# A change to a kernel

A Trainium2 kernel in Tile. Each change is traced through the code before it is run; then its result is given, and at the end why.

## The inputs

From the reference program:

~~~python
D_MODEL = 1024
BATCH = 1
SEQ = 512
DEPTH = 2
MEM_LEN = 256
EPS = 1e-6
NEG_INF = -1e30
FORCE_SCORE = 1e4
CONV_CH = 512
CONV_WIDTH = 31
NSA_HEADS = 8
NSA_KV_GROUPS = 2
NSA_HEAD_DIM = 64
CMP_BLOCK = 32
CMP_STRIDE = 16
CMP_HIDDEN = 256
SLC_BLOCK = 64
N_SELECT = 16
WINDOW = 512
NSA_QBLOCK = 64
MLA_HEADS = 4
Q_RANK = 384
KV_RANK = 256
QK_NOPE = 128
QK_ROPE = 64
V_DIM = 128
ROPE_THETA = 10000.0
ATTN_QBLOCK = 128
REL_BUCKETS = 32
REL_MAX_DIST = 128
XATTN_HEADS = 4
XATTN_HEAD_DIM = 128
FFN_HIDDEN = -(-8 * D_MODEL // (3 * 256)) * 256
IN_SIZES = (2 * CONV_CH, NSA_HEADS * NSA_HEAD_DIM, 6 * NSA_KV_GROUPS * NSA_HEAD_DIM, 3 * NSA_HEADS, Q_RANK, KV_RANK, QK_ROPE, 3 * D_MODEL)
IN_COLS = 2 * CONV_CH + NSA_HEADS * NSA_HEAD_DIM + 6 * NSA_KV_GROUPS * NSA_HEAD_DIM + 3 * NSA_HEADS + Q_RANK + KV_RANK + QK_ROPE + 3 * D_MODEL
kernel_name = 'hybrid_conformer_nsa_mla_block'
~~~

The reference program's inputs, by name, type and shape:

~~~text
x: float32 [1, 512, 1024]
mem: float32 [1, 256, 1024]
positions: int32 [1, 512]
rel_bias: float32 [32, 8]
norm_mix: float32 [2, 1024]
norm_xattn: float32 [2, 1024]
norm_mem: float32 [2, 1024]
norm_ffn: float32 [2, 1024]
norm_final: float32 [1024]
w_in: float32 [2, 1024, 6104]
conv_w: float32 [2, 31, 512]
conv_b: float32 [2, 512]
conv_ln_g: float32 [2, 512]
conv_ln_b: float32 [2, 512]
w_branch_conv: float32 [2, 512, 1024]
cmp_pos_k: float32 [2, 32, 64]
cmp_w1_k: float32 [2, 2048, 256]
cmp_b1_k: float32 [2, 256]
cmp_w2_k: float32 [2, 256, 64]
cmp_pos_v: float32 [2, 32, 64]
cmp_w1_v: float32 [2, 2048, 256]
cmp_b1_v: float32 [2, 256]
cmp_w2_v: float32 [2, 256, 64]
w_branch_nsa: float32 [2, 512, 1024]
mla_norm_q: float32 [2, 384]
mla_norm_kv: float32 [2, 256]
w_uq: float32 [2, 384, 768]
w_ukv: float32 [2, 256, 1024]
w_branch_mla: float32 [2, 512, 1024]
w_out: float32 [2, 1024, 1024]
w_xq: float32 [2, 1024, 512]
w_xkv: float32 [2, 1024, 1024]
w_xo: float32 [2, 512, 1024]
w_gate_up: float32 [2, 1024, 5632]
w_down: float32 [2, 2816, 1024]
~~~

## The kernel

This version passes the check below. Parts that the changes do not touch are left out, as marked.

~~~python
import math
from contextlib import ExitStack, nullcontext
from functools import partial
from itertools import chain, cycle, islice, product as pairs
import concourse.bass as bass
import concourse.tile as tile
from concourse import mybir
from concourse._compat import with_exitstack
F32 = mybir.dt.float32
F32R = mybir.dt.float32r
I32 = mybir.dt.int32
AF = mybir.ActivationFunctionType
OP = mybir.AluOpType
PSUM = bass.MemoryType.PSUM
DRAM = bass.MemoryType.DRAM
L = 2
T = 512
D = 1024
NT = T // 128
KD = D // 128
MEM = 256
EPS = 1e-6
NEG = -1e30
CH = 512
TAPS = 31
HEADS = 8
NCMP = 31
FFN = 2816
NBIAS = 640
Z_A, Z_B, Z_Q = 0, 512, 1024
Z_KC, Z_VC, Z_KS, Z_VS, Z_KW, Z_VW = 1536, 1664, 1792, 1920, 2048, 2176
Z_G, Z_CQ, Z_CKV, Z_KR = 2304, 2328, 2712, 2968
Z_M = 3032
def pieces(value, bits, n):
    out = []
    for _ in range(n - 1):
        e = math.frexp(value)[1]
        step = 2.0 ** (e - bits)
        part = math.floor(value / step) * step
        out.append(part)
        value -= part
    return out + [value]
@with_exitstack
def kernel_body(ctx, tc, x, mem, positions, rel_bias, norm_mix, norm_xattn, norm_mem, norm_ffn, norm_final,
# ... lines 45 to 50 left out
    low = ctx.enter_context(tc.tile_pool(name="low", bufs=1))
    cst = ctx.enter_context(tc.tile_pool(name="cst", bufs=1))
    sb = ctx.enter_context(tc.tile_pool(name="sb", bufs=1))
    odd = ctx.enter_context(tc.tile_pool(name="odd", bufs=1))
    ps = ctx.enter_context(tc.tile_pool(name="ps", bufs=1, space=PSUM))
    dr = ctx.enter_context(tc.tile_pool(name="dr", bufs=1, space=DRAM))
    BUFS = {"op": 36, "P": 6, "PTh": 2, "PTl": 2, "raw": 2, "wh": 3, "wl": 3, "o8": 1, "u": 2, "ca": 4, "BT": 2,
            "st": 16, "st2": 8, "gB": 1, "vec": 1, "kc": 1, "vc": 1, "g24": 1, "rst": 1, "vT": 1, "gm": 2}
    PBUFS = {"mm": 3, "pv": 1, "s": 2, "t": 2}
    ODD = {"u", "st2", "vT", "g24", "rst"}
    def new(tag, shape=(128, 512), dt=F32, name=None):
        return (odd if tag in ODD else sb).tile(list(shape), dt, name=name or tag, tag=tag, bufs=BUFS[tag])
    def bank(tag, name=None):
        return ps.tile([128, 512], F32, name=name or f"ps_{tag}", tag=tag, bufs=PBUFS[tag])
    def f(ap):
        return ap.bitcast(F32)
    end = object()
    def mm3(o, lh, ll, rh, rl, start, stop):
        nc.tensor.matmul(o, lh, rh, start=start, stop=False)
        nc.tensor.matmul(o, lh, rl, start=False, stop=False)
        tick(nc.tensor.matmul(o, ll, rh, start=False, stop=stop))
    def hilo(hi, lo, src, scale=None):
        if scale is None:
            nc.scalar.copy(hi, src)
            nc.vector.tensor_tensor(lo, src, f(hi), op=OP.subtract)
        else:
            nc.scalar.activation(hi, src, AF.Copy, scale=scale)
            nc.vector.scalar_tensor_tensor(lo, src, scale, f(hi), op0=OP.mult, op1=OP.subtract)
    def load(parts):
        raw = new("raw", (128, 2048))
        for view, src in parts(raw):
            nc.sync.dma_start(view, src)
        return raw
    def unit(src, shape):
        n = math.prod(shape)
        h = new("wh", (128, 1024), F32R)
        l = new("wl", (128, 1024), F32R)
        names = " ".join("abc"[:len(shape)])
        kw = dict(zip("abc", shape))
        hv = h[:, :n].rearrange(f"p ({names}) -> p {names}", **kw) if len(shape) > 1 else h[:, :n]
        lv = l[:, :n].rearrange(f"p ({names}) -> p {names}", **kw) if len(shape) > 1 else l[:, :n]
        hilo(hv, lv, src)
        return hv, lv
    def fm_blocks(w, cols, kt):
        per = 2048 // (kt * 128)
        for i in range(0, len(cols), per):
            c = cols[i:i + per]
            n = len(c)
            def parts(raw):
                rv = raw[:, :kt * n * 128].rearrange("p (k c) -> p k c", k=kt)
                j = 0
                while j < n:
                    e = j + 1
                    while e < n and c[e] == c[e - 1] + 128:
                        e += 1
                    yield (rv[:, :, j * 128:e * 128],
                           w[:, c[j]:c[j] + (e - j) * 128].rearrange("(k p) c -> p k c", p=128))
                    j = e
            raw = load(parts)
            rv = raw[:, :kt * n * 128].rearrange("p (k c) -> p k c", k=kt)
            for j in range(n):
                yield unit(rv[:, :, j * 128:(j + 1) * 128], (kt, 128))
    def fm_steps(o, wu, xs, kt, cols=((0, 512),)):
        wh, wl = wu
        for c0, c1 in cols:
            for k in range(kt):
                yield
                xh, xl = xs(k)
                mm3(o[:, c0:c1], wh[:, k, :], wl[:, k, :], xh[:, c0:c1], xl[:, c0:c1], k == 0, k == kt - 1)
    def run(steps):
        for _ in steps:
            pass
    def fm_gemm(*args):
        run(fm_steps(*args))
    mhalf = low.tile([128, 8], F32, name="mhalf")
    nc.vector.memset(mhalf, -0.5)
    warm = low.tile([128, 8], F32, name="warm")
    seen = low.tile([128, 1], F32, name="seen")
# ... lines 129 to 131 left out
    pos_i = low.tile([128, NT], I32, name="pos_i")
    pos_f = low.tile([128, NT], F32, name="pos_f")
    freq = low.tile([128, 56], F32, name="freq")
    ident = cst.tile([128, 128], F32, name="ident")
    ones = cst.tile([128, 128], F32, name="ones")
# ... lines 137 to 140 left out
    xd = dr.tile([T, D], F32, name="xd")
    vd = dr.tile([HEADS, NBIAS], F32, name="vd")
    md = dr.tile([4, 128, 2 * MEM], F32, name="md")
    hTh = cst.tile([128, KD, T], F32R, name="hTh")
    hTl = cst.tile([128, KD, T], F32R, name="hTl")
    def hx(k):
        return hTh[:, k, :], hTl[:, k, :]
    def rows_bcast(src, n):
        return bass.AP(tensor=src.tensor, offset=src.offset, ap=[[0, 128], [1, n]])
    def load_gain(vec):
        g = new("gB", (128, D))
        nc.scalar.dma_start(g, rows_bcast(vec, D))
        return g
    def rstd_of(ss, n):
        r = new("st", (128, 8), name="rs")
        if n == 2:
            nc.vector.scalar_tensor_tensor(r[:, 0:1], ss[:, 0:1], EPS, ss[:, 1:2], op0=OP.add, op1=OP.add)
        else:
            nc.vector.tensor_scalar(r[:, 0:1], ss[:, 0:1], EPS, None, op0=OP.add)
        latest["power"] = nc.gpsimd.tensor_tensor(r[:, 1:2], r[:, 0:1], mhalf[:, 0:1], op=OP.pow)
        return r[:, 1:2]
    def rstd_refined(ss):
        r = new("st", (128, 8), name="rs")
        v, s, a, t, w = (r[:, i:i + 1] for i in range(5))
        nc.vector.scalar_tensor_tensor(v, ss[:, 0:1], EPS, ss[:, 1:2], op0=OP.add, op1=OP.add)
        nc.scalar.activation(s, v, AF.Sqrt)
        nc.vector.reciprocal(a, s)
        nc.vector.scalar_tensor_tensor(t, a, v, a, op0=OP.mult, op1=OP.mult)
        nc.vector.scalar_tensor_tensor(w, t, -3.0, a, op0=OP.add, op1=OP.mult)
        return w
    def square(ss, halves, hn, i):
        hn[i] = new("P", name="hn")
        nc.scalar.activation(hn[i], halves[i], AF.Square, scale=1.0 / 32.0, accum_out=ss[:, i:i + 1])
    def second_squared(halves):
        ss, hn = new("st", (128, 8), name="ss"), {}
        square(ss, halves, hn, 1)
        return ss, hn
# ... lines 178 to 190 left out
    def turn(src, n):
        tp = bank("t")
        for c in range(n):
            nc.tensor.transpose(tp[:, c * 128:(c + 1) * 128], src[:, c * 128:(c + 1) * 128], ident)
        return tp
    def norm_to_hT(halves, g, t, keep=None):
        for turned in norm_then_turn(halves, g, t, keep):
            turned(None)
    def norm_then_turn(halves, g, t, keep=None, begun=None):
        def turned(i, h, product):
            with tc.issue_after(product.ins) if product else nullcontext():
                tp = turn(h, 4).rearrange("p (k c) -> p k c", k=4)
            if keep is not None:
                for dst, k in keep[i]:
                    nc.scalar.copy(dst[:, :, t * 128:(t + 1) * 128], tp[:, k:k + dst.shape[1], :])
            hilo(hTh[:, 4 * i:4 * i + 4, t * 128:(t + 1) * 128], hTl[:, 4 * i:4 * i + 4, t * 128:(t + 1) * 128], tp)
        return [partial(turned, i, h) for i, h in enumerate(norm_rows(halves, g, begun))]
    def turn_next(turns):
        for turned in turns.pop(0) if turns else ():
            turned(latest["product"])
    def first_tokens(x, g, raws):
        keep = tc.keep_in_program_order
        factors, hn, banks, ws = {}, {}, {}, {}
        def factor(t):
            ss = new("st", (128, 8), name="ss")
            hn[t] = [new("P", name="hn") for _ in range(2)]
            for c in range(2):
                keep(nc.scalar.activation(hn[t][c], x(t)[c], AF.Square, scale=1.0 / 32.0, accum_out=ss[:, c:c + 1]))
            r = new("st", (128, 8), name="rs")
            keep(nc.vector.scalar_tensor_tensor(r[:, 0:1], ss[:, 0:1], EPS, ss[:, 1:2], op0=OP.add, op1=OP.add))
            nc.gpsimd.tensor_tensor(r[:, 1:2], r[:, 0:1], mhalf[:, 0:1], op=OP.pow)
            factors[t] = r[:, 1:2]
        def normed(t, c):
            keep(nc.vector.scalar_tensor_tensor(hn[t][c], x(t)[c], factors[t], g[:, c * 512:(c + 1) * 512],
                                                op0=OP.mult, op1=OP.mult))
        def kept_split(hi, lo, src):
            keep(nc.scalar.copy(hi, src))
            keep(nc.vector.tensor_tensor(lo, src, f(hi), op=OP.subtract))
        def turned(t, c):
            k, s = slice(4 * c, 4 * c + 4), slice(t * 128, (t + 1) * 128)
            kept_split(hTh[:, k, s], hTl[:, k, s], turn(hn[t][c], 4).rearrange("p (k c) -> p k c", k=4))
        def weights(i):
            h, lo = (new(w, (128, 1024), F32R)[:, 0:688].rearrange("p (k c) -> p k c", k=2) for w in ("wh", "wl"))
            kept_split(h, lo, raws[i // 2][:, i % 2 * 2:i % 2 * 2 + 2, :])
            return [(2 * i + j, h[:, j, :], lo[:, j, :]) for j in range(2)]
# ... lines 236 to 258 left out
    def show(name, ap, view=None):
        if dbg is not None and name in dbg:
            dst = dbg[name] if view is None else view(dbg[name])
            nc.sync.dma_start(dst, ap)
    cosT = cst.tile([128, NT, 32], F32, name="cosT")
    sinT = cst.tile([128, NT, 32], F32, name="sinT")
    nsinT = cst.tile([128, NT, 32], F32, name="nsinT")
# ... lines 266 to 290 left out
    def bias_rows():
        rb = new("st", (128, 8), name="rb")[0:33]
        nc.vector.memset(rb, NEG)
        nc.sync.dma_start(rb[0:32], rel_bias)
        for c0, c1 in ((0, 512), (512, NBIAS)):
            oh = new("ca", name="oh")
            nc.sync.dma_start(oh[0:33, 0:c1 - c0], c_onehot[:, c0:c1])
            v = bank("s")
            nc.tensor.matmul(v[0:HEADS, 0:c1 - c0], rb, oh[0:33, 0:c1 - c0], start=True, stop=True)
            s = new("ca", name="vs")
            nc.vector.tensor_copy(s[0:HEADS, 0:c1 - c0], v[0:HEADS, 0:c1 - c0])
            nc.scalar.dma_start(vd[:, c0:c1], s[0:HEADS, 0:c1 - c0])
    def back(ap, first, step, n):
        return bass.AP(tensor=ap.tensor, offset=ap.offset + first, ap=[list(x) for x in ap.ap[:-1]] + [[-step, n]])
    def tm_gemm(accs, units, ks, kt, ahead, turns):
        held = []
        def run(group, t):
            for k, wh, wl in group:
                xh, xl = ks(k)
                xh, xl = xh[:, t * 128:(t + 1) * 128], xl[:, t * 128:(t + 1) * 128]
                o = accs[t][:, 0:wh.shape[-1]]
                nc.tensor.matmul(o, xh, wh, start=k == 0, stop=False)
                nc.tensor.matmul(o, xh, wl, start=False, stop=False)
                latest["product"] = nc.tensor.matmul(o, xl, wh, start=False, stop=k == kt - 1)
# ... lines 315 to 326 left out
    def stack_q(dst, src, odd, scale):
        a, b = (slice(64, 128), slice(0, 64)) if odd else (slice(0, 64), slice(64, 128))
        nc.scalar.activation(dst[a], src[a], AF.Copy, scale=scale)
        nc.vector.scalar_tensor_tensor(dst[b], src[a], scale, f(dst[a]), op0=OP.mult, op1=OP.subtract)
    def stack_k(da, db, src, second):
        r = slice(64, 128) if second else slice(0, 64)
        o = slice(0, 64) if second else slice(64, 128)
        nc.scalar.copy(da[r], src[r])
        nc.scalar.copy(da[o], src[r])
        nc.vector.tensor_tensor(db[r], src[r], f(da[r]), op=OP.subtract)
        nc.scalar.copy(db[o], db[r])
    def summed(l):
        W, V, O = w_gate_up[l], w_down[l], w_out[l]
        n, rows = FFN - 256, 64
        up = {i: dr.tile([512, n], F32, name=f"up{l}_{i}") for i in (0, 2)}
        down = {i: dr.tile([128, FFN // 256, 512], F32, name=f"down{l}_{i}") for i in range(4)}
        mixed = {i: dr.tile([128, D // 256, 512], F32, name=f"mixed{l}_{i}") for i in range(4)}
        def added(s, w):
            for dst, src in ((0, w[1][0]), (2, w[0][0]), (1, w[0][0]), (3, w[0][1])):
                if dst in s:
                    yield s[dst], src, None
            for dst, src in ((0, w[1][1]), (2, w[1][0]), (1, s[0]), (3, s.get(1))):
                if dst in s:
                    yield s[dst], src, OP.add
        def rows_of(V, sums):
            for j in range(V.shape[0] // 256):
                yield from added({i: t[:, j, :] for i, t in sums.items()},
                                 [[V[(2 * j + e) * 128:(2 * j + e + 1) * 128, o:o + 512] for e in range(2)]
                                  for o in (0, 512)])
        def steps():
            for r, c in pairs(range(0, 512, rows), (0, n // 2)):
                yield from added({i: t[r:r + rows, c:c + n // 2] for i, t in up.items()},
                                 [[W[q + r:q + r + rows, o + 256 + c:o + 256 + c + n // 2] for q in (0, 512)]
                                  for o in (0, FFN)])
            yield from rows_of(O, mixed)
            yield from rows_of(V, down)
        return up, down, mixed, steps()
    def combine(group):
        (b11, b12), (b21, b22) = (h[0:2] for h in group)
        tc.cur_priority += 100000
        nc.vector.tensor_tensor(b11, b11, b12, op=OP.subtract)
        nc.vector.tensor_tensor(b21, b22, b21, op=OP.subtract)
        nc.vector.tensor_tensor(b21, b21, b11, op=OP.add)
        nc.vector.tensor_tensor(b12, b22, b12, op=OP.subtract)
        tc.cur_priority -= 100000
    latest = {}
    paced = {"due": 0.0, "rate": 0.0, "issued": 0, "steps": iter(())}
    def tick(product):
        latest["product"] = product
        paced["due"] += paced["rate"]
        if paced["due"] >= 1.0:
            paced["due"] -= 1.0
            for dst, src, op in islice(paced["steps"], 1):
                paced["issued"] += 1
                d = nc.gpsimd.dma_start(dst, src, accum_op=op) if op else nc.gpsimd.dma_start(dst, src)
                tc.add_manual_dep(d.ins, product.ins.name, mybir.DependencyInfo(
                    mybir.DependencyClass.Sync, mybir.DependencyReason.DATA), reason="paced")
    def mix(l, x_src, g_mix, x_now, more_x, spill_x, turns, memory):
        W = w_in[l]
        def tm_load(k0, n=4, between=lambda: None):
            def parts(raw):
                rv = raw[:, :4 * 344].rearrange("p (k c) -> p k c", k=4)
                for k in range(0, 4, n):
                    for j, c0, c1 in ((0, Z_VS, Z_KW), (128, Z_VW, Z_CQ), (280, Z_KR, Z_M)):
                        yield (rv[:, k:k + n, j:j + c1 - c0],
                               W[(k0 + k) * 128:(k0 + k + n) * 128, c0:c1].rearrange("(k p) c -> p k c", p=128))
                    if k == 0:
                        between()
            return load(parts)[:, :4 * 344].rearrange("p (k c) -> p k c", k=4)
# ... lines 396 to 420 left out
        def x_units():
            n = KD // len(tm_raw)
            for i, rv in enumerate(tm_raw):
                for k in range(0, n, 2):
                    if l == 0 and i * n + k < 6:
                        continue
                    h, lo = unit(rv[:, k:k + 2, :], (2, 344))
                    yield [(i * n + k + j, h[:, j, :], lo[:, j, :]) for j in range(2)]
# ... lines 429 to 446 left out
        V = [new("op", (128, 4, 128), F32R, name="V") for t in range(NT)]
        def rope(dst, src, n, t):
            s4 = src.rearrange("p h (q d) -> p h q d", q=2)
            d4 = dst.rearrange("p h (q d) -> p h q d", q=2)
            tmp = new("P", name="rt")
            nc.vector.tensor_tensor(tmp[:, 0:n * 64].rearrange("p (h d) -> p h d", d=32),
                                    src.rearrange("p h (q d) -> p (h q) d", q=2),
                                    cosT[:, t, None, :].to_broadcast([128, 2 * n, 32]), op=OP.mult)
            nc.vector.tensor_tensor(d4[:, :, 0, :], s4[:, :, 1, :],
                                    nsinT[:, t, None, :].to_broadcast([128, n, 32]), op=OP.mult)
            nc.vector.tensor_tensor(d4[:, :, 1, :], s4[:, :, 0, :],
                                    sinT[:, t, None, :].to_broadcast([128, n, 32]), op=OP.mult)
            nc.vector.tensor_tensor(dst, dst, tmp[:, 0:n * 64].rearrange("p (h d) -> p h d", h=n), op=OP.add)
# ... lines 460 to 500 left out
        for i, wu in enumerate(fm_blocks(W, [Z_CQ, Z_CQ + 128, Z_CQ + 256, Z_CKV, Z_CKV + 128], KD)):
# ... lines 502 to 512 left out
        X = {}
# ... lines 514 to 516 left out
        def projected(then, *args):
            p = bank("mm")
            yield from fm_steps(p, next(blocks), hx, KD)
            then(p, *args)
# ... lines 521 to 541 left out
        def stacked_keys(p, b):
            for g in range(2):
                K2[b, g] = (new("op", dt=F32R), new("op", dt=F32R))
                stack_k(*K2[b, g], p, g == 1)
        def stacked_queries(p, h):
            for o in range(2):
                Q2[h + o] = new("op", dt=F32R)
                stack_q(Q2[h + o], p, o == 1, 0.125)
# ... lines 550 to 581 left out
        def ordered(part, ins):
            first[part] = ins
            if "biased" in first and 1 in first:
                tc.add_manual_dep(first.pop("biased").ins, first[1].ins.name, mybir.DependencyInfo(
                    mybir.DependencyClass.NoSync, mybir.DependencyReason.DATA), reason="behind the GELU")
# ... lines 587 to 631 left out
        def pump(n):
            for _ in range(n):
                next(filler, None)
        def until(part):
            while part not in done:
                next(filler)
        def braid(main, other):
            while True:
                for _ in range(2):
                    if next(main, end) is end:
                        return
                    yield
                if next(other, end) is not end:
                    yield
# ... lines 646 to 655 left out
        def queries(h0):
            wn = unit(rq[h0 // 2][:, :, :, 0:128], (3, 2, 128))
            for h in range(h0, h0 + 2):
                p = bank(next(idle))
                c = h - h0
                for k in range(3):
                    mm3(p, wn[0][:, k, c, :], wn[1][:, k, c, :], cqT[k][0], cqT[k][1], k == 0, k == 2)
                qn[h] = (new("op", dt=F32R), new("op", dt=F32R))
                hilo(qn[h][0], qn[h][1], p)
# ... lines 665 to 671 left out
            def weights(c0):
                w = new("wh", (128, 1024), F32R), new("wl", (128, 1024), F32R)
                for k in range(2):
                    hilo(w[0][:, k * 512:(k + 1) * 512].rearrange("p (h c) -> p h c", h=4),
                         w[1][:, k * 512:(k + 1) * 512].rearrange("p (h c) -> p h c", h=4), rv[:, k, :, c0:c0 + 128])
                wk.append(w)
# ... lines 678 to 685 left out
        def keys(h):
            p = bank(next(idle))
            for k in range(2):
                c = slice(k * 512 + h * 128, k * 512 + (h + 1) * 128)
                mm3(p, wk[0][0][:, c], wk[0][1][:, c], ckvT[k][0], ckvT[k][1], k == 0, k == 1)
            kn[h] = (new("op", dt=F32R), new("op", dt=F32R))
            kf = new("P", name="kf")
            nc.vector.tensor_tensor(kf, p, rk, op=OP.mult)
            hilo(kn[h][0], kn[h][1], kf)
        def values():
            for t in range(NT):
                p = bank(next(idle))
                s = slice(t * 128, (t + 1) * 128)
                for k in range(2):
                    c = slice(k * 512, (k + 1) * 512)
                    mm3(p, ckvT[k][0][:, s], ckvT[k][1][:, s], wk[1][0][:, c], wk[1][1][:, c], k == 0, k == 1)
                Vm[t] = (new("op", dt=F32R), new("op", dt=F32R))
                hilo(Vm[t][0], Vm[t][1], p, rst[:, 4 + t:5 + t])
# ... lines 704 to 708 left out
        def head_scores(h):
            P = [None] * NT
            for i in range(NT - 1, -1, -1):
                n = (i + 1) * 128
                q = slice(i * 128, (i + 1) * 128)
                S = bank("s")
# ... lines 715 to 773 left out
        def conv_swish(m):
            tp = bank("mm")
            for t in range(NT):
                nc.tensor.transpose(tp[:, t * 128:(t + 1) * 128], cn[t][:, m * 128:(m + 1) * 128], ident)
            y = new("ca", name="cy")
            th = new("u", (128, T + TAPS - 1), name="cth")
            nc.scalar.activation(y, tp, AF.Identity, bias=lb[:, m:m + 1], scale=lg[:, m:m + 1])
            nc.scalar.activation(th[:, 0:T], tp, AF.Tanh, bias=hb[:, 4 + m:5 + m], scale=hb[:, m:m + 1])
            nc.vector.scalar_tensor_tensor(y, th[:, 0:T], 1.0, y, op0=OP.add, op1=OP.mult)
            cS.append((new("op", dt=F32R), new("op", dt=F32R)))
            hilo(cS[m][0], cS[m][1], y, 0.5)
        def split4(src):
            r = []
            for k in range(4):
                r.append((new("op", dt=F32R), new("op", dt=F32R)))
                hilo(r[k][0], r[k][1], src[k])
            return r
        acc = []
        fin = []
        def keep_mix(m, y):
            if m % 4 == 0:
                fin.append([[new("op", (128, 2, 256), dt, name="mix") for dt in (F32, F32, F32R, F32R)] for _ in range(2)])
            d = [v[:, m % 4 // 2, :] for v in fin[-1][m % 2]]
            for i in range(2):
                q = slice(i * 256, (i + 1) * 256)
                nc.vector.tensor_tensor(d[i], acc[m][:, q], y[:, q], op=OP.add)
            hilo(d[2], d[3], d[0], 0.5)
            if m % 4 == 3:
                combine(fin[-1])
        def merge_steps(b, w, act):
            blocks = fm_blocks(W, [Z_M + b * D + 128 * m for m in range(KD)], KD)
            def gate():
                p = bank("mm")
                yield from fm_steps(p, next(blocks), hx, KD)
                gt = new("gm")
                nc.scalar.activation(gt, p, AF.Tanh, scale=0.5)
                ahead.append(gt)
            ahead = []
            yield from gate()
            for m in range(KD):
# ... lines 814 to 824 left out
                for k in range(4):
                    yield
                    mm3(y, wh[:, k, e:e + 128], wl[:, k, e:e + 128], act[k][0], act[k][1], k == 0, k == 3)
                gt = ahead.pop(0)
                if b == 2:
                    acc.append(new("op", name="acc"))
# ... lines 831 to 840 left out
        def begin(g, i):
            if g not in tables:
                tables[g] = []
                for r in range(2):
                    tab = new("gB" if g == 1 and r == 0 else "BT", (128, 2, 512))
                    nc.sync.dma_start(tab, bass.AP(tensor=vd.tensor, offset=vd.offset + (4 * g + 2 * r) * NBIAS,
                                                   ap=[[1, 128], [NBIAS, 2], [1, 512]]))
                    tables[g].append(tab)
            return g24[:, i, g * 12:(g + 1) * 12].rearrange("p (h b) -> p h b", b=3), tables[g]
        def compressed_scores(g, i):
# ... lines 851 to 854 left out
            S = bank("s")
# ... lines 856 to 858 left out
            A = new("P", name="Pc")
# ... lines 860 to 882 left out
        def branch_scores(g, i, b, hs):
# ... lines 884 to 889 left out
            r = new("st", (128, 8), name="sr")
            m = len(hs)
            P = []
            for h0 in range(0, m, per):
                group = range(h0, min(h0 + per, m))
                S = bank("s")
# ... lines 896 to 916 left out
        def compressed_mix(g, i, P):
# ... lines 918 to 922 left out
            hilo(pc[0:32], pc[32:64], tp[0:32])
            def product():
                until("values")
                pump(2)
                pvs[g, i] = bank("pv")
                nc.tensor.matmul(pvs[g, i], vc[:, g, :], pc, start=True, stop=False)
            yield product
        def branch_mix(g, i, b, hs, P):
            m = len(hs)
            per = 4 // m
            for j0 in range(0, i + 1, per):
# ... lines 934 to 942 left out
                def products(js=js, ph=ph, pl=pl):
                    o = pvs[g, i][:, hs[0] * 128:(hs[0] + m) * 128]
                    last = b == 1 and js[-1] == i and hs[-1] == 3
                    for j in js:
                        c = slice((j - js[0]) * m * 128, (j - js[0] + 1) * m * 128)
                        nc.tensor.matmul(o, V[j][:, 2 * b + g, :], ph[:, c], start=False, stop=False)
                        nc.tensor.matmul(o, V[j][:, 2 * b + g, :], pl[:, c], start=False, stop=last and j == i)
                    if last:
                        mixture(g, i)
                yield products
        def mixture(g, i):
            q = slice(i * 128, (i + 1) * 128)
            pv = pvs[g, i]
            if not o_nsa:
                o_nsa.append(new("o8", (128, 4, T), name="o_nsa"))
            half = new("P", name="oh")
            nc.scalar.copy(half[0:64], pv[64:128])
            hv = half.rearrange("p (m o c) -> p m o c", m=2, o=2)
            vv = pv.rearrange("p (m o c) -> p m o c", m=2, o=2)
            for o in range(2):
                nc.vector.tensor_tensor(o_nsa[0][o * 64:(o + 1) * 64, 2 * g:2 * g + 2, q], vv[0:64, :, o, :],
                                        hv[0:64, :, o, :], op=OP.add)
        def work():
# ... lines 966 to 981 left out
            p = bank("mm")
            yield from braid(fm_steps(p, next(blocks), hx, KD), cmp_v)
            yield from cmp_v
            next(out_v)
# ... lines 986 to 994 left out
            jobs = {84 + 3 * t: (conv_stats, t) for t in range(NT)} | {99 + 3 * m: (conv_swish, m) for m in range(4)}
            for n, _ in enumerate(chain(merge_steps(2, w_branch_mla[l], o_mla), merge_steps(0, w_branch_conv[l], cS))):
                if n in jobs:
                    yield
# ... lines 999 to 1003 left out
        queries(2)
        kv_raw = load(lambda raw: [(raw.rearrange("p (k c) -> p k c", k=2),
                                    w_ukv[l].rearrange("(k p) c -> p k c", p=128))])
        filler = work()
        means = bank(next(idle))
        for i, q in enumerate(sq):
            for t in range(NT):
                nc.tensor.matmul(means[:, i * 4 + t:i * 4 + t + 1], q[:, t * 128:(t + 1) * 128], ones[:, 0:1],
# ... lines 1012 to 1029 left out
        qpe = [None] * 4
        def turned(m):
            tp = bank(next(idle))
            for t in range(NT):
                nc.tensor.transpose(tp[:, t * 128:(t + 1) * 128], qrot[t][:, m * 128:(m + 1) * 128], ident)
            for o in range(2):
                qpe[2 * m + o] = new("op", dt=F32R)
                stack_q(qpe[2 * m + o], tp, o == 1, 1.0)
        for h in range(4):
            pump(2)
            keys(h)
            if h < 2:
                turned(h)
        values()
        units = [(head_scores, head_mix, (h,)) for h in range(4)]
# ... lines 1045 to 1052 left out
        def start(n):
            nonlocal started
            while started < min(n, len(units)):
                P = None
                scores, _, args = units[started]
                for P in scores(*args):
                    yield
                ready.append(P)
                started += 1
        paced["rate"] = 0.17
        for _ in start(1):
            pump(3)
        def products():
            pass
        for u, (_, mix, args) in enumerate(units):
            if u == 4:
                paced["rate"] = 0.235
# ... lines 1070 to 1079 left out
        run(filler)
        acts = split4([o_nsa[0][:, k, :] for k in range(4)])
        rows = memory(vT[:, 173:181])
        for n, _ in enumerate(merge_steps(1, w_branch_nsa[l], acts)):
            if n % 16 == 4:
                next(rows, None)
        return fin
    def raw_halves():
        return cycle([v[:, i] for v in [new("raw", (128, 2, 1024)) for _ in range(2)] for i in range(2)])
    def row_units(w, kt):
        places = raw_halves()
        for k in range(kt):
            v = next(places)
            nc.sync.dma_start(v, w[k * 128:(k + 1) * 128, :])
            h, lo = unit(v, (1024,))
            yield k, h, lo
    def residual(acts, kt, w, xs, after, tail=2, then={}):
        tags = ("t", "t", "s", "s", "mm", "mm", "mm", "pv")
        accs = [bank(tag) for tag in tags]
        held = []
        def tokens(a, t):
            if len(a.shape) == 3:
                return a[:, t // 2, t % 2 * 128:(t % 2 + 1) * 128]
            return a[:, t * 128:(t + 1) * 128]
        def run(group, t):
            for c in range(2):
                for k, wh, wl in group:
                    xh, xl = (tokens(a, t) for a in acts(k))
                    o = accs[2 * t + c]
                    r = slice(c * 512, (c + 1) * 512)
                    nc.tensor.matmul(o, xh, wh[:, r], start=k == 0, stop=False)
                    nc.tensor.matmul(o, xh, wl[:, r], start=False, stop=False)
                    tick(nc.tensor.matmul(o, xl, wh[:, r], start=False, stop=k == kt - 1))
        for u in row_units(w, kt):
            then.get(u[0], lambda: None)()
            held.append(u)
            if len(held) > tail:
                g = [held.pop(0)]
                for t in range(NT):
                    run(g, t)
        for t in range(NT):
            run(held, t)
            for c in range(2):
                nc.vector.tensor_tensor(xs[t][c], xs[t][c], accs[2 * t + c], op=OP.add)
            after(t)
    def load_x(src, xs, tiles=range(NT), queues=(nc.sync, nc.sync)):
        for t in tiles:
            hs = []
            for c in range(2):
                h = new("op", name="x")
                latest["x"] = queues[c].dma_start(h, src[t * 128:(t + 1) * 128, c * 512:(c + 1) * 512])
                hs.append(h)
            xs.append(hs)
        return xs
    def block_residual(W, sums, kept, split, xs, more_x, before, after, turns, hold, joined=False):
        N = len(kept)
        low = slice(0, 512), slice(512, 1024)
        quarters = W.rearrange("(j e p) c -> e p j c", e=2, p=128)
        b11, b12, b21, b22 = ([k[e][i] for k in kept] for e in range(2) for i in range(2))
        e11, e21 = ([(k[e][2], k[e][3]) for k in kept] for e in range(2))
        def fourth(n):
            v = new("P", (128, 2, 256), name="t2")[:, 0:b11[n].shape[1], :]
            nc.vector.scalar_tensor_tensor(v, b11[n], -1.0, b22[n], op0=OP.mult, op1=OP.subtract)
            return split(v, 2, n)
        parts = [(quarters[0][:, :, low[0]], lambda n: None), (quarters[1][:, :, low[0]], fourth),
                 (sums[1], lambda n: split(b12[n], 3, n)), (sums[2], lambda n: split(b21[n], 4, n)),
                 (quarters[1][:, :, low[1]], lambda n: split(b11[n], 5, n)), (sums[0], lambda n: split(b22[n], 6, n)),
                 (sums[3], lambda n: None)]
        tags = (("t", "t"), ("s", "s"), ("mm", "mm"), ("mm", "pv"), ("t", "t"), ("s", "s"), ("mm", "mm"))
        if joined:
            tags = (("s", "s"), None, ("mm", "mm"), ("mm", "pv"), ("s", "s"), ("mm", "mm"), None)
        U = [None] * 2
        last_sums = []
        def add(o, a, b, op=OP.add):
            nc.vector.tensor_tensor(o, a, b, op=op)
        def later(o, a, op=OP.add):
            tc.cur_priority += 0 if joined else 100000
            add(o, o, a, op)
            tc.cur_priority -= 0 if joined else 100000
        def done(i, t, p):
            x, y = xs[t], xs[2 + t]
            if joined and i in (0, 5):
                U[t] = new("op", name="U")
                nc.scalar.copy(U[t], p)
                if i == 5:
                    def minus(t=t, y=y):
                        add(y[1], y[1], U[t], OP.subtract)
                        before(2 + t)
# ... lines 1168 to 1181 left out
            elif i == 4:
                add(x[1], x[1], p, OP.subtract)
                after(t)
            elif i == 5:
                add(y[0], y[0], p)
                add(y[1], y[1], p, OP.subtract)
                before(2 + t)
            else:
                add(y[0], y[0], p)
                after(2 + t)
        nj = W.shape[0] // 256
        side = e11
        places = latest["places"] = raw_halves()
        for i, (w, ahead) in enumerate(parts):
            goes_on = joined and i in (1, 6)
            kw = {"skip_group_check": True} if goes_on else {}
            accs = accs if goes_on else [bank(tag) for tag in tags[i]]
            then = []
            def run(n, u, t):
                for k in range(u[0].shape[1]):
                    j = 2 * n + k
                    xh, xl = (v[:, k, t * 128:(t + 1) * 128] for v in side[n])
                    nc.tensor.matmul(accs[t], xh, u[0][:, k, :], start=j == 0 and not goes_on, stop=False, **kw)
                    nc.tensor.matmul(accs[t], xh, u[1][:, k, :], start=False, stop=False, **kw)
                    tick(nc.tensor.matmul(accs[t], xl, u[0][:, k, :], start=False, stop=j == nj - 1, **kw))
            held = []
            for n in range(N):
                j = 2 * n
                m = min(2, nj - j)
                v = next(places).rearrange("p (k c) -> p k c", k=2)[:, 0:m]
                nc.sync.dma_start(v, w[:, j:j + m, :])
                held.append((n, unit(v, (m, 512))))
                then.append(ahead(n))
                if i == 6 and n == N - 1:
                    for minus in last_sums:
                        minus()
                if n + hold < N:
                    for t in range(2):
                        run(*held[0], t)
                    held = []
                elif i < 6 or n == N - 1:
                    for t in range(2):
                        for h in held:
                            run(*h, t)
                        if i == 6 and t == 0 and N == 2:
                            turn_next(turns)
                    held = []
                if i == 5 and n in (2, 3):
                    turn_next(turns)
            if i == 0:
# ... lines 1232 to 1236 left out
            else:
                side = then
    def spill(xs):
        for t in range(NT):
            for c in range(2):
                nc.gpsimd.dma_start(xd[t * 128:(t + 1) * 128, c * 512:(c + 1) * 512], xs[t][c])
    xin = x[0]
    x_src = xin
    xs = load_x(xin, [], (0,), (nc.sync, nc.scalar))
    with tc.issue_after(latest["x"].ins):
        g_mix = load_gain(norm_mix[0])
        asked = nc.scalar.dma_start(ident, c_ident)
# ... lines 1249 to 1252 left out
    for l in range(L):
        mT = []
        def memory(g_mem):
# ... lines 1256 to 1265 left out
            for i in range(4):
# ... lines 1267 to 1288 left out
                yield
        fin = mix(l, x_src, g_mix, lambda t: xs[t], lambda tiles: load_x(xin, xs, tiles), lambda: spill(xs), turns, memory)
        xs = []
        def mx(k):
            return [w[:, (k % 2) * 256:(k % 2 + 1) * 256] for w in mT[k // 2]]
        g_x = load_gain(norm_xattn[l])
        begun = {}
        def second(t):
            begun[t] = second_squared(xs[t])
        def normed(t):
            turns.append(norm_then_turn(xs[t], g_x, t, begun=begun.get(t)))
        def mix_home(i, n):
            if i > 4:
                k = 4 * (i - 5) + 2 * n
                return [h[:, k:k + 2, 256:512] for h in (hTh, hTl)]
            return [new(tag, (128, 2, 256), F32R, name="side") for tag in (("PTh", "PTl") if i == 4 else ("op", "op"))]
        def mix_split(v, i, n):
            h, lo = mix_home(i, n)
            hilo(h, lo, v, 0.5)
            return h, lo
        paced["rate"] = 0.0
        block_residual(w_out[l], mix_sums, fin, mix_split, xs, lambda: load_x(x_src, xs), second, normed, turns, 2,
                       True)
        show(f"xmix{l}_0", xs[0][0])
        paced["rate"] = 0.17
        kx = [(new("PTh", dt=F32R, name="kx"), new("PTl", dt=F32R, name="kx")) for _ in range(2)]
        for h, wu in enumerate(fm_blocks(w_xkv[l], [128 * h for h in range(4)], KD)):
            p = bank("mm")
            for k in range(KD):
                a, b = mx(k)
                mm3(p[:, 0:256], wu[0][:, k, :], wu[1][:, k, :], a, b, k == 0, k == KD - 1)
            c = slice((h % 2) * 256, (h % 2 + 1) * 256)
            hilo(kx[h // 2][0][:, c], kx[h // 2][1][:, c], p[:, 0:256])
            turn_next(turns)
        qx = []
        blocks = fm_blocks(w_xq[l], [128 * h for h in range(4)], KD)
        def queries():
            p = bank("mm")
            fm_gemm(p, next(blocks), hx, KD)
            qx.append((new("op", dt=F32R, name="qx"), new("op", dt=F32R, name="qx")))
            hilo(qx[-1][0], qx[-1][1], p)
        sc = 128 ** -0.5
        def probabilities(m):
            P = []
            for i in range(NT):
                q = slice(i * 128, (i + 1) * 128)
                S = bank("s")
# ... lines 1336 to 1353 left out
            return P
        ox = []
        def mixed(m, P):
            for o in range(2):
                h = 2 * m + o
                pv = bank("pv")
                for t in range(2):
# ... lines 1361 to 1366 left out
                    hc = slice(h * 128, (h + 1) * 128)
                    mm3(pv, vx[t][0][:, hc], vx[t][1][:, hc], ph, pl, t == 0, t == 1)
                ox.append((new("op", dt=F32R, name="ox"), new("op", dt=F32R, name="ox")))
                hilo(ox[h][0], ox[h][1], pv)
        g_f = load_gain(norm_ffn[l])
        queries()
        queries()
        queries()
        P0 = probabilities(0)
        queries()
        vx = [(new("op", dt=F32R, name="vx"), new("op", dt=F32R, name="vx")) for _ in range(2)]
        pm = [bank("mm"), bank("mm")]
        for k0 in range(0, KD, 4):
            raw = load(lambda raw: [(raw.rearrange("p (k c) -> p k c", k=4),
                                     w_xkv[l][k0 * 128:(k0 + 4) * 128, 512:1024].rearrange("(k p) c -> p k c", p=128))])
            rv = raw.rearrange("p (k c) -> p k c", k=4)
            for k1 in range(0, 4, 2):
                wh, wl = unit(rv[:, k1:k1 + 2, :], (2, 512))
                for k2 in range(2):
                    k = k0 + k1 + k2
                    a, b = mx(k)
                    for t in range(2):
                        s = slice(t * 128, (t + 1) * 128)
                        mm3(pm[t], a[:, s], b[:, s], wh[:, k2, :], wl[:, k2, :], k == 0, k == KD - 1)
        for t in range(2):
            hilo(vx[t][0], vx[t][1], pm[t])
        mixed(0, P0)
        P1 = probabilities(1)
        mixed(1, P1)
        hlow = new("o8", (128, 4, 512), name="hlow")
        hhigh = [new("BT", (128, 2, 512), name="hhigh") for _ in range(2)]
        keep = [[(hlow, 0)], [(hhigh[0], 0), (hhigh[1], 2)]]
        paced["rate"] = 0.0
        residual(lambda k: ox[k], 4, w_xo[l], xs, lambda t: norm_to_hT(xs[t], g_f, t, keep))
        for t in range(NT):
            for c in range(2):
                nc.sync.dma_start(xd[t * 128:(t + 1) * 128, c * 512:(c + 1) * 512], xs[t][c])
        show(f"xx{l}_0", xs[0][0])
        last = l == L - 1
        assert paced["issued"] >= 96
        paced["rate"] = 0.11
        g_next = load_gain(norm_final if last else norm_mix[l + 1])
        plain = iter(["op"] * 12 + ["u"] * 2 + ["o8"] * 4 + ["BT"] * 4)
        halved = iter(["op"] * 8 + ["ca"] * 4 + ["PTh", "PTl"] * 2 + ["gm"] * 2 + ["h"] * 4)
        quarter = iter([h[:, k:k + 2, 256:512] for h in (hTh, hTl) for k in (0, 2)])
        shared = {"o8": [], "BT": []}
        def home(tags, dt):
            tag = next(tags)
            if tag == "h":
                return next(quarter)
            if tag in shared:
                if not shared[tag]:
                    n = 4 if tag == "o8" else 2
                    t = new(tag, (128, n, 2, 256), dt, name="a4")
                    shared[tag] += [t[:, i] for i in range(n)]
                return shared[tag].pop(0)
            if tag == "u":
                return new("u", (128, T + TAPS - 1), dt, name="au")[:, 0:T].rearrange("p (j c) -> p j c", j=2)
            return new(tag, (128, 2, 256), dt, name="a")
        kept = []
        def act_slot(m):
            if m % 4 == 0:
                kinds = [(plain, F32)] * 2 + [(halved, F32R)] * 2
                if m + 4 <= FFN // 128:
                    group = [[home(*kind) for kind in kinds] for _ in range(2)]
                else:
                    group = [[t[:, i:i + 1, :] for t in (home(*kind) for kind in kinds[::2]) for i in range(2)]
                             for _ in range(2)]
                kept.append(group)
            return [v[:, m % 4 // 2, :] for v in kept[-1][m % 2]]
        def keep_act(m, a, b, sign=1.0):
            d = act_slot(m)
            for i in range(2):
                q = slice(i * 256, (i + 1) * 256)
                nc.vector.scalar_tensor_tensor(d[i], a[:, q], sign, b[:, q], op0=OP.mult, op1=OP.mult)
            hilo(d[2], d[3], d[0])
            if m % 4 == 3 or m == FFN // 128 - 1:
                combine(kept[-1])
        q0, q1 = slice(0, 256), slice(256, 512)
        rT = [[None] * 4 for _ in range(4)]
        def token_sums(kk):
            k2 = slice(2 * kk, 2 * kk + 2)
            r11, r12 = hlow[:, k2, q0], hlow[:, k2, q1]
            r21, r22 = hhigh[kk][:, :, q0], hhigh[kk][:, :, q1]
            t = [new("P", (128, 2, 256), name="t") for _ in range(4)]
            tc.cur_priority += 100000
            nc.vector.tensor_tensor(t[0], r11, r12, op=OP.subtract)
            nc.vector.tensor_tensor(t[2], r22, r12, op=OP.subtract)
            nc.vector.scalar_tensor_tensor(t[1], t[0], -1.0, r22, op0=OP.mult, op1=OP.subtract)
            nc.vector.scalar_tensor_tensor(t[3], t[1], -1.0, r21, op0=OP.mult, op1=OP.subtract)
            for i in range(4):
                h, lo = new("op", (128, 2, 256), F32R, name="rh"), new("op", (128, 2, 256), F32R, name="rl")
                hilo(h, lo, t[i])
                for k in range(2):
                    rT[i][2 * kk + k] = h[:, k, :], lo[:, k, :]
            tc.cur_priority -= 100000
        token_sums(0)
        cols = [0, 128, FFN, FFN + 128]
        pg = {}
        for i, wu in enumerate(fm_blocks(w_gate_up[l], cols, KD)):
            m = i % 2
            p = bank("mm")
            fm_gemm(p, wu, hx, KD, ((0, 256), (256, 512)))
            if i < 2:
                s = new("P", name="sg")
                act_ins = nc.scalar.activation(s, p, AF.Silu)
                pg[m] = s
                if i == 0:
                    with tc.issue_after(act_ins.ins):
                        token_sums(1)
            else:
                keep_act(m, pg[m], p)
        def columns(w, c, k0, k1):
            return w[k0 * 128:k1 * 128, c:c + 256].rearrange("(k p) c -> p k c", p=128)
        def product(o, w, j, xs4):
            c = slice(j * 128, (j + 1) * 128)
            for k in range(4):
                xh, xl = xs4(k)
                mm3(o, w[0][:, k, c], w[1][:, k, c], xh, xl, k == 0, k == 3)
        def twice(v):
            return v[:, None, :].to_broadcast([128, 2, 256])
        def halves(v):
            return v.rearrange("p (a b) -> p a b", a=2)
        x11 = lambda k: (hTh[:, k, q0], hTl[:, k, q0])
        x21 = lambda k: (hTh[:, 4 + k, q0], hTl[:, 4 + k, q0])
        x22 = lambda k: (hTh[:, 4 + k, q1], hTl[:, 4 + k, q1])
        side = lambda i: lambda k: rT[i][k]
        W = w_gate_up[l]
        raws = raw_halves()
        def fetch(w, c, k0):
            v = next(raws).rearrange("p (k c) -> p k c", k=4)
            nc.sync.dma_start(v, columns(w, c, k0, k0 + 4))
            return v
        def split(v):
            return unit(v, (4, 256))
        for m in range(2, FFN // 128, 2):
# ... lines 1503 to 1510 left out
            for j in range(2):
                product(p1[j][:, q0], u, j, x11)
                nc.scalar.copy(g[j][:, q0], p1[j][:, q0])
            s01 = fetch(sums[0], c - 256, 0)
            u = split(s01)
            for j in range(2):
                product(p75[j][:, q1], u, j, side(0))
            gate1 = fetch(W, c, 4)
            u = split(gate1)
            nc.vector.tensor_tensor(s01, s01, gate0, op=OP.add)
            for j in range(2):
                product(p26[j][:, q0], u, j, x21)
            u = split(s01)
            nc.vector.tensor_tensor(gate1, gate1, s01, op=OP.add)
            for j in range(2):
                product(p26[j][:, q1], u, j, side(1))
                nc.vector.tensor_tensor(halves(ka[j]), halves(p26[j]), twice(g[j][:, q0]), op=OP.add)
            u = split(gate1)
            for j in range(2):
                product(p43[j][:, q1], u, j, x22)
            u = split(fetch(sums[2], c - 256, 0))
            for j in range(2):
                product(p75[j][:, q0], u, j, side(2))
                nc.vector.tensor_tensor(halves(kb[j]), halves(p75[j]), twice(ka[j][:, q1]), op=OP.add)
                nc.vector.tensor_tensor(ka[j][:, q1], p75[j][:, q1], kb[j][:, q0], op=OP.add)
                nc.scalar.activation(ka[j][:, q0], ka[j][:, q0], AF.Silu)
            u = split(fetch(W, FFN + c, 4))
            for j in range(2):
                product(p43[j][:, q0], u, j, side(3))
                nc.vector.tensor_tensor(g[j], p43[j], kb[j], op=OP.add)
                nc.scalar.activation(g[j][:, q1], g[j][:, q1], AF.Silu)
                keep_act(m + j, g[j], ka[j], -1.0)
        assert not list(paced["steps"])
        if not last:
            sums, next_down, mix_sums, paced["steps"] = summed(1)
            paced["issued"], paced["rate"] = 0, 0.0
            def before(t):
                pass
            def after(t):
                turns.append(norm_then_turn(xs[t], g_next, t, begun=begun.get(t)))
        else:
            def before(t):
                begun[t] = second_squared(xs[t])
                scaled[t] = new("ca", name="xg")
                if t == 2:
                    nc.vector.tensor_tensor(scaled[t], xs[t][1], g_next[:, 512:1024], op=OP.mult)
                else:
                    nc.vector.scalar_tensor_tensor(scaled[t], xs[t][1], -0.5, g_next[:, 512:1024], op0=OP.mult, op1=OP.mult)
                    nc.scalar.activation(warm[:, 0:1], begun[t][0][:, 1:2], AF.Sqrt)
            def after(t):
                rows = slice(t * 128, (t + 1) * 128)
                if t < 2:
                    for c, h in enumerate(norm_rows(xs[t], g_next)):
                        nc.sync.dma_start(out[0, rows, c * 512:(c + 1) * 512], h)
                    return
                ss, hn = begun[t]
                square(ss, xs[t], hn, 0)
                r = rstd_of(ss, 2) if t == 2 else rstd_refined(ss)
                nc.vector.scalar_tensor_tensor(hn[0], xs[t][0], r, g_next[:, 0:512], op0=OP.mult, op1=OP.mult)
                if t == 2:
                    nc.vector.tensor_scalar(g_next[:, 0:512], g_next[:, 0:512], -0.5, None, op0=OP.mult)
                nc.sync.dma_start(out[0, rows, 0:512], hn[0])
                nc.scalar.activation(hn[1], scaled[t], AF.Copy, scale=r)
                nc.scalar.dma_start(out[0, rows, 512:1024], hn[1])
        xs, begun, scaled = [], {}, {}
        def down_split(v, i, n):
            h, lo = (new("op", (128, 2, 256), F32R, name=n)[:, 0:v.shape[1], :] for n in ("th", "tl"))
            hilo(h, lo, v)
            return h, lo
        block_residual(w_down[l], down_sums, kept, down_split, xs, lambda: load_x(xd, xs), before, after, turns,
                       3 if last else 2)
        if not last:
# ... lines 1583 to 1585 left out
_INS = ['x', 'mem', 'positions', 'rel_bias', 'norm_mix', 'norm_xattn', 'norm_mem', 'norm_ffn', 'norm_final',
        'w_in', 'conv_w', 'conv_b', 'conv_ln_g', 'conv_ln_b', 'w_branch_conv',
        'cmp_pos_k', 'cmp_w1_k', 'cmp_b1_k', 'cmp_w2_k', 'cmp_pos_v', 'cmp_w1_v', 'cmp_b1_v', 'cmp_w2_v',
        'w_branch_nsa', 'mla_norm_q', 'mla_norm_kv', 'w_uq', 'w_ukv', 'w_branch_mla', 'w_out',
        'w_xq', 'w_xkv', 'w_xo', 'w_gate_up', 'w_down']
_OUTS = [((1, T, D), 'float32')]
def constants():
# ... lines 1593 to 1609 left out
def kernel(**inputs):
# ... lines 1611 to 1618 left out
    for name, a in given.items():
        a = _np.ascontiguousarray(a)
        arrays[f"in_{name}_dram"] = a
        args.append(nc.dram_tensor(f"in_{name}_dram", a.shape, _mybir.dt.from_np(a.dtype), kind="ExternalInput").ap())
    for i, (shape, dtype) in enumerate(_OUTS):
        dt = _mybir.dt.from_np(_np.dtype(dtype))
        args.append(nc.dram_tensor(f"out_{i}_dram", shape, dt, kind="ExternalOutput").ap())
# ... lines 1626 to 1630 left out
~~~

## The check

Each version is built for the chip and then run in the instruction-level simulator with its race detector on. The run must end, and the outputs must be finite and agree with the reference within bounds. A version can fail by a data race, a semaphore race, a deadlock, NaN or inf, wrong values, a read of memory that it has not written, or a refusal by the build. The simulator fills memory that was never written with NaN and refuses most reads of bytes that still belong to an earlier tile. Tile gives a tile its slot at its first write; tiles of one tag take their slots in the order in which the code first writes them, while other ready work may be reordered; a deadlock over slots is found when the kernel is built.

## Change 1, to the kernel above

~~~diff
--- before.py
+++ after.py
@@ -1110,6 +1110,8 @@
                     nc.tensor.matmul(o, xh, wh[:, r], start=k == 0, stop=False)
                     nc.tensor.matmul(o, xh, wl[:, r], start=False, stop=False)
                     tick(nc.tensor.matmul(o, xl, wh[:, r], start=False, stop=k == kt - 1))
+                    made[t].append(latest["product"])
+        made = [[] for _ in range(NT)]
         for u in row_units(w, kt):
             then.get(u[0], lambda: None)()
             held.append(u)
@@ -1121,7 +1123,7 @@
             run(held, t)
             for c in range(2):
                 nc.vector.tensor_tensor(xs[t][c], xs[t][c], accs[2 * t + c], op=OP.add)
-            after(t)
+            after(t, made[t][-2 * len(held):])
     def load_x(src, xs, tiles=range(NT), queues=(nc.sync, nc.sync)):
         for t in tiles:
             hs = []
@@ -1397,7 +1399,19 @@
         hhigh = [new("BT", (128, 2, 512), name="hhigh") for _ in range(2)]
         keep = [[(hlow, 0)], [(hhigh[0], 0), (hhigh[1], 2)]]
         paced["rate"] = 0.0
-        residual(lambda k: ox[k], 4, w_xo[l], xs, lambda t: norm_to_hT(xs[t], g_f, t, keep))
+        held_turns = []
+        def normed_f(t, made):
+            tc.cur_priority -= 2000
+            for n in ((2, 2) if t == 2 else (0, 1) if t == 3 else ()):
+                held_turns[0].pop(0)(made[n])
+            tc.cur_priority += 2000
+            if t > 1:
+                held_turns.pop(0)
+            held_turns.append(norm_then_turn(xs[t], g_f, t, keep))
+        residual(lambda k: ox[k], 4, w_xo[l], xs, normed_f)
+        for turns_of in held_turns:
+            for turned in turns_of:
+                turned(None)
         for t in range(NT):
             for c in range(2):
                 nc.sync.dma_start(xd[t * 128:(t + 1) * 128, c * 512:(c + 1) * 512], xs[t][c])
~~~

### Trace

1. The diff, hunk by hunk.
 - In `residual`, `run` gains `made[t].append(latest["product"])` after each `tick(...)`, and `made = [[] for _ in range(NT)]` is bound after `run` is defined. It touches Python lists only.
 - `after(t)` becomes `after(t, made[t][-2 * len(held):])`.
 - At the call, `norm_to_hT` is replaced by `normed_f`. The norms are still traced per token tile. The transposes (bank tag "t"), the `keep` copies (`hlow` tag "o8", `hhigh` tag "BT") and the `hTh`/`hTl` splits are delayed, some with `tc.cur_priority` lowered by 2000. The "P" tiles that hold normed rows live longer.
 - A loop after `residual` issues the turns that remain, with `None`.

2. Are the new names bound before use? `run` reads `made` as a closure variable of `residual`. Its first call comes in the `row_units` loop, after `made` is bound. In `normed_f`, `made` is the parameter. `held_turns` is only mutated, so it needs no `nonlocal`. The loop variable `turned` becomes a local of `tile_trunk_kernel`. The printed `norm_then_turn`, `turn_next` and `first_tokens` each bind their own `turned`, so nothing there changes meaning. `turns` is not rebound, because the new loop uses `turns_of`. The only printed call of `residual` is the changed one; `block_residual` calls its own `after`.

3. What does `made` hold? Here kt = 4 and tail = 2. Units 0 and 1 are held. At unit 2, unit 0 runs for all four t, and each t appends 2 entries (c = 0, 1). At unit 3, unit 1 runs and adds 2 more. `held` then keeps units 2 and 3. `run(held, t)` appends 4: c0k2, c0k3, c1k2, c1k3. The slice is `[-4:]`, exactly those four, so indices 0, 1 and 2 all exist. `tick` stores the matmul in `latest["product"]` before the append, so each entry is the object whose `.ins` `turned` already uses elsewhere.

4. The callback by hand.
 - t = 0: the tuple is empty, no pop, append turns(0).
 - t = 1: append turns(1); the list is [turns0, turns1].
 - t = 2: `(2, 2)` pops both partials of turns0 with c1k2 of t = 2. `held_turns.pop(0)` drops the empty list, and turns(2) is appended.
 - t = 3: `(0, 1)` pops both partials of turns1 with c0k2 and c0k3 of t = 3. The empty list is dropped and turns(3) is appended.
 - After `residual`: turns2 and turns3 run with `None`.
 Each `norm_then_turn` list has two partials if `norm_rows` yields two halves. Its body is left out, but `keep` has two entries indexed by `i`, and the last layer's printed use writes each yielded half at `c * 512`. All eight turns are therefore made once, with t, `keep`, i and h captured per call.

5. Can the delayed turns read stale rows? The list comprehension runs `norm_rows` to the end, so the writes of h are traced before any transpose of h. `xs[t]` is not altered by later tiles, since `xs[t][c]` is added only in its own t iteration. The tracked read-after-write edge covers each transpose.

6. Do "P" slots suffice? "P" has 6. `square` makes one `hn` per half, so pairs for t = 0 and 1 take 4. At t = 2 the transposes of tile 0 are traced first, and then the third pair takes slots 5 and 6. At t = 3 the next pair needs tile 0's slots, whose last readers are transposes already traced. Afterwards `token_sums(0)` asks for four more; the tenants by then are rows whose turns have all been traced. Every release precedes the demand in code order, and no transpose depends on a later "P" tile. Any scratch in the omitted `norm_rows` is not visible.

7. Do banks close a cycle? `tags` takes all eight: t, t, s, s, mm, mm, mm, pv. The first turned bank of tag "t" follows accs[0] and accs[1], whose last readers are the adds at t = 0. Turns0 uses both slots. Turns1 needs them back after the `keep` copies and the hi/lo split of turns0, which need only ScalarE and VectorE and the tiles `hlow`, `hhigh` and hT. The accumulators being filled at t = 2 and 3 are in mm, mm, mm and pv, allocated before. The `issue_after` edge goes from transpose to an earlier-traced matmul, and that matmul needs only its operands and its own bank. The graph stays acyclic.

8. Can a transpose landing inside the accumulation at t = 2 or 3 damage it? The Trainium skill's PSUM page says a `first_mm` clears bits over the whole 2 KiB bank of the quadrants written, and only that bank. The transposes write bank "t", while the open groups sit in other banks. After the transposes issued behind c1k2, the remaining matmuls carry `start=False` to their own bank, and their bits are intact. ScalarE and VectorE reads of a "t" bank follow its transposes by tracked edges, and the next tile in that slot waits for those reads, so TensorE meets neither of them there.

9. Does the lowered priority break order? It is balanced: -2000, then +2000, with no return in between. Priority only ranks ready work; dependencies and the first-write order of a tag remain. For tag "t", all earlier tenants are also earlier in code.

10. What about the destinations? `hlow` and `hhigh` are first written at turns0, now later, and are allocated before any later "o8" or "BT" tile. The former `hTh` readers (`queries`) are traced before. `token_sums(0)` and the gate products read `hlow` and hT after the final loop, so all four column blocks are written. `g_next` reuses the single "gB" slot after the norm of tile 3, traced inside `residual`; turns do not read `g_f`.

11. Are operands new to any engine? Transposes, copies and splits have the same shapes and memories as before. `paced["rate"]` is 0.0 here, and the added append issues nothing.

12. Weighing. The riskiest new access is the "P" pair of tile 3 reusing tile 0's rows while their transposes were postponed. It is closed by `held_turns[0].pop(0)(made[n])` at t = 2, which traces those readers before that pair. Second is transposing amid open groups, closed by separate banks. The forecast is that the version will pass; the doubt left is in the omitted `norm_rows`.

Verdict before the run: it passes the check (chance of passing: 90 in 100).

### Result

The version passed the check.

## Why change 1 passed

A near version read memory that it had not written, or went out of bounds:

~~~text
RuntimeError: Attempt to read data for sbuf tensor hlow_6154 (id: 891) accessed memory that's potentially conflicting with
  - mT_4873 (line 62, id: 705)
~~~

From that version to this one:

~~~diff
--- before.py
+++ after.py
@@ -1402,10 +1402,15 @@
         held_turns = []
         def normed_f(t, made):
+            tc.cur_priority -= 2000
             for n in ((2, 2) if t == 2 else (0, 1) if t == 3 else ()):
                 held_turns[0].pop(0)(made[n])
+            tc.cur_priority += 2000
             if t > 1:
                 held_turns.pop(0)
             held_turns.append(norm_then_turn(xs[t], g_f, t, keep))
         residual(lambda k: ox[k], 4, w_xo[l], xs, normed_f)
+        for turns_of in held_turns:
+            for turned in turns_of:
+                turned(None)
         for t in range(NT):
             for c in range(2):
@@ -1476,8 +1481,5 @@
             m = i % 2
             p = bank("mm")
-            for n, _ in enumerate(fm_steps(p, wu, hx, KD, ((0, 256), (256, 512)))):
-                if i == 0 and n in (6, 8):
-                    for turned in held_turns.pop(0):
-                        turned(latest["product"] if n == 6 else None)
+            fm_gemm(p, wu, hx, KD, ((0, 256), (256, 512)))
             if i < 2:
                 s = new("P", name="sg")
~~~

The easiest place to break was the move of the turns for tiles 2 and 3 past the end of `residual`. Those turns write columns 256:512 of `hlow` and `hhigh` through `nc.scalar.copy(dst[:, :, t * 128:(t + 1) * 128], ...)`. `token_sums(0)` reads exactly those columns in `r12 = hlow[:, k2, q1]` and `r22`.

Here the loop `for turns_of in held_turns: ... turned(None)` stands straight after `residual(...)`. All four column blocks are therefore traced before `token_sums(0)`.

The near version lacked that loop. It popped the remaining turns inside the first gate product, at `n in (6, 8)`, which stands after `token_sums(0)`. The read of `q1` thus had no earlier traced write to wait for, and its bytes still counted as another tile's. The message names the read tile, `hlow_6154`, and the older one, `mT_4873`. The message does not name the reading instruction, but in the printed code `token_sums(0)` is the only reader of `hlow` traced before the postponed writes.

The deciding rule, that a read which the simulator checks must follow in code the writes of all its bytes, fits the stated check and this message. The priority lines in the same diff do not change that trace order.

On a chip. No chip run of this version is shown, and a pass in the simulator leaves that open.

The trace in hindsight. Step 10 decided it: "`token_sums(0)` and the gate products read `hlow` and hT after the final loop, so all four column blocks are written". That is the line the near version violates. Step 12 ranked the "P" pair of tile 3 as the riskiest access and did not name the `hlow` read; the near version's run points to the latter. Steps 4 and 6 rested on the left-out body of `norm_rows`; the pass settles that its yields and its scratch fit this order, and the build found no slot cycle of the kind steps 6 and 7 examined.

To carry over. When writes of column blocks of a tile are postponed past a loop, find the first reader of each postponed block and check that the block is written before it in code, not only before the consumer the delay was designed around.
